# A change to a kernel

A Trainium2 kernel in Tile. Each change is traced through the code before it is run; then its result is given, and at the end why.

## The inputs

From the reference program:

~~~python
D_MODEL = 1024
BATCH = 1
SEQ = 256
DEPTH = 2
D_MIX = D_MODEL
DIFF_HEADS = 4
DIFF_HD = 32
DIL_HEADS = 4
DIL_HD = 64
DIL_PATTERNS = ((128, 1), (512, 4), (2048, 16))
MLA_HEADS = 4
MLA_Q_LORA = 384
MLA_KV_LORA = 128
MLA_NOPE = 64
MLA_ROPE = 32
MLA_V = 64
ROPE_THETA = 10000.0
SWA_HEADS = 4
SWA_KV_HEADS = 2
SWA_HD = 64
SWA_WINDOW = 128
Q_BLOCK = 128
BAND_BLOCK = 128
D_FF = 2816
N_EXPERTS = 8
TOP_K = 2
D_FF_EXPERT = 3584
MOE_BLOCK = 256
RMS_EPS = 1e-6
NEG_INF = -1e30
N_ALIBI = DIFF_HEADS + DIL_HEADS + SWA_HEADS
IN_WIDTHS = (
    DIFF_HEADS * 2 * DIFF_HD, DIFF_HEADS * 2 * DIFF_HD, DIFF_HEADS * 2 * DIFF_HD,
    DIL_HEADS * DIL_HD, DIL_HEADS * DIL_HD, DIL_HEADS * DIL_HD,
    MLA_Q_LORA, MLA_KV_LORA, MLA_ROPE,
    SWA_HEADS * SWA_HD, SWA_KV_HEADS * SWA_HD, SWA_KV_HEADS * SWA_HD,
)
IN_COLS = 2592
kernel_name = 'hybrid_parallel_heads_diff_dilated_mla_swa_moe'
_drawn_inputs = setup_inputs
def setup_inputs(seed: int = 0) -> dict:
    key = jax.random.key(seed)
    ks = jax.random.split(key, 24)
    n_dense = (DEPTH + 1) // 2
    n_moe = DEPTH // 2
    nrm = lambda k, shape, sc: jax.random.normal(k, shape, jnp.float32) * sc
    gain = lambda k, shape: 1.0 + 0.02 * jax.random.normal(k, shape, jnp.float32)
    return {
        'x': nrm(ks[0], (BATCH, SEQ, D_MODEL), 1.0),
        'attn_norm': gain(ks[1], (DEPTH, D_MODEL)),
        'w_in': nrm(ks[2], (DEPTH, D_MODEL, IN_COLS), D_MODEL ** -0.5),
        'w_out': nrm(ks[3], (DEPTH, D_MIX, D_MODEL), D_MIX ** -0.5),
        'diff_lambda': nrm(ks[4], (DEPTH, 4, DIFF_HD), 0.1),
        'diff_subln': gain(ks[5], (DEPTH, 2 * DIFF_HD)),
        'mla_q_norm': gain(ks[6], (DEPTH, MLA_Q_LORA)),
        'mla_w_uq': nrm(ks[7], (DEPTH, MLA_Q_LORA, MLA_HEADS * (MLA_NOPE + MLA_ROPE)), MLA_Q_LORA ** -0.5),
        'mla_kv_norm': gain(ks[8], (DEPTH, MLA_KV_LORA)),
        'mla_w_ukv': nrm(ks[9], (DEPTH, MLA_KV_LORA, MLA_HEADS * (MLA_NOPE + MLA_V)), MLA_KV_LORA ** -0.5),
        'swa_sinks': nrm(ks[10], (DEPTH, SWA_HEADS), 0.5),
        'ffn_norm': gain(ks[11], (DEPTH, D_MODEL)),
        'ffn_w1': nrm(ks[12], (n_dense, D_MODEL, D_FF), D_MODEL ** -0.5),
        'ffn_w3': nrm(ks[13], (n_dense, D_MODEL, D_FF), D_MODEL ** -0.5),
        'ffn_w2': nrm(ks[14], (n_dense, D_FF, D_MODEL), D_FF ** -0.5),
        'moe_router': nrm(ks[15], (n_moe, D_MODEL, N_EXPERTS), D_MODEL ** -0.5),
        'moe_w1': nrm(ks[16], (n_moe, N_EXPERTS, D_MODEL, D_FF_EXPERT), D_MODEL ** -0.5),
        'moe_w3': nrm(ks[17], (n_moe, N_EXPERTS, D_MODEL, D_FF_EXPERT), D_MODEL ** -0.5),
        'moe_w2': nrm(ks[18], (n_moe, N_EXPERTS, D_FF_EXPERT, D_MODEL), D_FF_EXPERT ** -0.5),
        'final_norm': gain(ks[19], (D_MODEL,)),
    }
def setup_inputs(seed=0):
    import zlib
    import numpy as np
    out = dict(_drawn_inputs(seed))
    spreads = {}
    factors = {'mla_q_norm': 8.0, 'mla_kv_norm': 2.954, 'final_norm': 2.841}
    for name, (base, spread) in spreads.items():
        noise = np.random.default_rng([zlib.crc32(name.encode()), seed]).standard_normal(out[name].shape)
        drawn = base * np.exp(spread * noise) if base else spread * noise
        out[name] = jnp.asarray(drawn.astype(out[name].dtype))
    for name, factor in factors.items():
        out[name] = (out[name] * factor).astype(out[name].dtype)
    return out
~~~

## The kernel

This version passes the check below. Parts that the changes do not touch are left out, as marked.

~~~python
import math
from contextlib import ExitStack
import numpy as np
import concourse.bass as bass
import concourse.tile as tile
from concourse import mybir
from concourse._compat import with_exitstack
import concourse._compat as _compat
def _quiet(msg, *args, **kwargs):
    pass
_compat.warn_once_per_call_stack = _quiet
_compat.log.warn_once_per_call_stack = _quiet
# ... lines 13 to 24 left out
S = 256
D = 1024
KC = 8
# ... lines 28 to 30 left out
FE = 3584
NJ = FE // 512
EPS = 1e-6
NEG = -1e30
UNIT = 2048
PIECE = 1024
WARM = 12
RING = 512
ONCE = ("g1", "yy")
RETIRE = {1: "g1", 3: "yy"}
FAR = 4096.0
CFG = (9, 5, 4)
MAHEAD = 4
TAHEAD = 2
SMALL = 2
C_QA, C_KA, C_VA, C_QB, C_KB, C_VB, C_CQ, C_CKV, C_KPE, C_QD, C_KD, C_VD = (
    0, 256, 512, 768, 1024, 1280, 1536, 1920, 2048, 2080, 2336, 2464)
def _chunks(w, cols):
    k = w.shape[0] // 128
    return w.reshape(k, 128, w.shape[1])[:, :, cols].transpose(1, 0, 2)
KINDS = "dlms"
ORDER = ("""
    p0 i0 j0 p1 i1 j1 p2 i2 j2 i3 p3 j3 cq0 cq1 ac cq2 rs cq3 cq c2 dk0 set cn dq0 dq1 rr dk1 dq dk c0 va0 va1 va2
    c1 va3 va u1 u0 r1 d00 sq0 r0 vb0 d00 d01 sq1 t10 d00 t00 t01 x00 x01 lq0 sq x10 d01 d00 d00 d10 vb1 d01 d10 d11
    lq1 d01 d00 d01 d10 t11 lq d11 d11 vb lk0 m00 d10 x11 sk0 m00 d11 d01 d10 d01 m00 d11 lk1 m10 d10 m00 lk d11 sk
    m01 d11 m11 m10 m10 m01 m10 m00 m01 m01 m11 s00 d11 m01 m11 s01 m10 d11 d01 m11 s00 m11 s00 d01 s00 s11 m01 m11
    wd1 m01 m11 s00 s01 s01 l00 s01 l00 l10 s11 s10 wd0 s10 s10 s01 s11 wm0 s10 s10 l00 l01 s11 s11 s01 l01 l11 l00
    s11 wm1 s01 l11 s11 l11 l01 l10 l00 l01 l10 l10 l01 ws0 l11 l10 l11 l01 l11 l11 l01 ws1 z0 a0 z1 q0 a1 e0 a2 q1
    e1 a3 e2 q2 f0 e3 f1 h0 q3 h1 fr
""", """
    cq0 ac cq1 cq2 rs cq3 cq c2 dk0 rr cn dq0 dk1 set va0 c1 c0 dq1 dk va1 va2 va3 dq va u1 r1 u0 r0 d00 sq0 vb0 t00
    d00 d01 sq1 t01 x00 sq d00 t10 x01 lq0 d01 d10 d00 d01 x10 vb1 d00 d10 d11 d10 lq1 vb t11 d01 d00 d01 m00 d10
    sk0 lq d11 d11 m00 d01 lk0 d11 x11 d10 m10 sk d11 d01 lk1 d10 m00 lk m00 d11 m01 d11 m10 m11 m10 m00 m01 m01 m10
    m01 m11 s01 m01 d11 d11 s00 m11 m10 d01 m11 s00 m11 s00 d01 s11 s00 m01 m01 m11 wd1 s00 m11 s01 s01 s01 s11 l00
    s10 wd0 l00 s01 s10 s10 s11 s10 l01 wm0 s10 s11 l10 l01 l00 s01 s11 l00 l11 s01 s11 wm1 l11 l10 l01 l11 s11 l00
    l01 l01 l10 l10 l11 ws0 l10 l11 l01 l11 l11 l01 ws1 z0 a0 a1 q0 e0 z1 a2 q1 q2 e1 a3 e2 e3 f0 f1 h0 q3 fr h1
""")
LAST = "l"
def _pieces(l):
    out = []
    for tok in ORDER[l].split():
        if tok[:-1] in ("cq", "va", "vb", "dq", "dk", "lq", "lk", "sq", "sk", "z") or tok[0] == "w":
            out.append(tok)
        elif tok in ("u0", "u1") and "up0" not in out:
            out += ["up0", "up1"]
    return out
def _layer_units(l):
    units = []
    for tok in _pieces(l):
        if units and len(units[-1]) < 2 and tok[:2] != "cq":
            units[-1].append(tok)
        else:
            units.append([tok])
    return units
def _piece_size(tok):
    return {"va": 832, "up": 768 if tok == "up0" else 896}.get(tok[:2], 1024)
def _t1_units():
    units = []
    for l in range(2):
        units += [[_piece_size(t) for t in u] for u in _layer_units(l)]
        if l == 0:
            units += [[1024, 1024]] * (3 * NF0 // 2)
    return units
def _pack_t1(w_in, w_out, w_uq, w_ukv, w1, w3, w2):
    sizes = [n for u in _t1_units() for n in u]
    units = [sum(u) for u in _t1_units()]
    starts = np.cumsum([0] + [128 * u for u in units]).tolist()
    out = np.empty(starts[-1], np.float32)
    where = []
    for i, u in enumerate(_t1_units()):
        o = 0
        for n in u:
            where.append((i, o, n))
            o += n
    done = [0]
    def put(p):
        i, o, n = where[done[0]]
        assert p.size == 128 * n, (p.shape, n)
        out[starts[i]:starts[i + 1]].reshape(128, units[i])[:, o:o + n] = p.reshape(128, n)
        done[0] += 1
# ... lines 111 to 117 stand in the diff
        if k == "va":
            c = np.concatenate([r(C_KPE, C_KPE + 32), r(C_VA, C_VA + 256), r(C_VD, C_VD + 128)])
            return _chunks(w, c)[:, 2 * i:2 * i + 2]
        if k == "vb":
            return _chunks(w, r(C_VB, C_VB + 256))[:, 4 * i:4 * i + 4]
        if k == "up":
            q = _chunks(w_uq[l], r(384))
            return q[:, 0:2] if i == 0 else np.concatenate([q[:, 2], _chunks(w_ukv[l], r(512))[:, 0]], axis=1)
        if k in ("dq", "dk", "lq", "lk", "sk"):
            c = {"dq": C_QA, "dk": C_KA, "lq": C_QB, "lk": C_KB, "sk": C_KD}[k] + 128 * i
            return _chunks(w, r(c, c + 128))
        if k == "sq":
            c = C_QD + 64 * i
            return _chunks(w, np.concatenate([r(c, c + 64), r(c + 128, c + 192)]))
        if k == "z":
            g = KINDS.index(LAST)
            return wo[:, 2 * g:2 * g + 2, 512 * i:512 * i + 512]
        return wo[:, 2 * KINDS.index(k[1]) + i]
    for l in range(2):
        for u in _layer_units(l):
            for tok in u:
                put(piece(l, tok))
        if l == 0:
            w2c = w2[0].reshape(NF0, 128, D).transpose(1, 0, 2)
            for i in range(NF0 // 2 + 1):
                for f in (2 * i, 2 * i + 1):
                    if f < NF0:
                        put(_chunks(w1[0], r(128 * f, 128 * f + 128)))
                        put(_chunks(w3[0], r(128 * f, 128 * f + 128)))
                for f in (2 * i - 2, 2 * i - 1):
                    if f >= 0:
                        put(w2c[:, f])
    assert done[0] == len(sizes)
    return out
def _pack_moe(w1, w3, w2):
    out = np.empty((E, NJ, 3, 128, 4096), np.float32)
    for e in range(E):
        for j in range(NJ):
            c = slice(512 * j, 512 * j + 512)
            out[e, j, 0] = w1[e][:, c].reshape(KC, 128, 512).transpose(1, 0, 2).reshape(128, 4096)
            out[e, j, 1] = w3[e][:, c].reshape(KC, 128, 512).transpose(1, 0, 2).reshape(128, 4096)
            out[e, j, 2] = w2[e][c].reshape(4, 128, D).transpose(1, 0, 2).reshape(128, 4096)
    out[-1, -1, 2] = w2[-1][512 * (NJ - 1):].reshape(4, 128, 2, 512).transpose(1, 2, 0, 3).reshape(128, 4096)
    return out
N_ATT = 256 + 12 * 256 + 2 * 64
N_CST = 128 + 128 + 64 + 128 + 10
def _slopes():
    s = 2.0 ** (-8.0 * (np.arange(12) + 1) / 12)
    return s[0::3].astype(np.float32), s[1::3].astype(np.float32), s[2::3].astype(np.float32)
def _consts():
    p = np.arange(128)[:, None]
    c = np.arange(256)[None, :]
    dist = 128 + p - c
    causal = np.where(dist >= 0, 0.0, NEG)
    near = (dist >= 0) & (dist <= 127)
    cnt = (dist >= 0) * ((dist <= 128) * 1.0 + (dist % 4 == 0) + (dist % 16 == 0))
    logc = np.log(np.maximum(cnt, 1.0))
    sa, sb, sd = (s.astype(np.float64) for s in _slopes())
    bias = [np.where(dist >= 0, -s * dist, NEG) for s in sa]
    bias += [np.where(cnt > 0, logc - s * dist, NEG) for s in sb]
    bias += [np.where(near, -s * dist, NEG) for s in sd]
    inv = np.float32(10000.0) ** (-np.arange(0, 32, 2, dtype=np.float32) / np.float32(32))
    ang = np.arange(256, dtype=np.float32)[:, None] * inv[None, :].astype(np.float32)
    cos = np.cos(ang).astype(np.float32).reshape(2, 128, 16).transpose(1, 0, 2)
    sin = np.sin(ang).astype(np.float32).reshape(2, 128, 16).transpose(1, 0, 2)
    rope = np.concatenate([cos, cos, -sin, sin], axis=2).reshape(128, 128)
    att = np.concatenate([causal] + bias + [rope], axis=1).astype(np.float32)
    assert att.shape[1] == N_ATT
    q = np.arange(128)[None, :]
    low = np.broadcast_to((np.arange(8)[None, :] < np.arange(8)[:, None]).reshape(1, 64), (128, 64))
    ids = np.concatenate([p - FAR, p + 128 - FAR, np.broadcast_to(128 * np.arange(8)[None, :] + 1, (128, 8))], axis=1)
    cst = np.concatenate([p == q, np.broadcast_to(q, (128, 128)), low, p < q, ids], axis=1).astype(np.float32)
    assert cst.shape[1] == N_CST
    return att, cst
P_QKV, P_LAM, P_SUB, P_SINK, P_FIN, P_MOE, N_PAR = 0, 1024, 1280, 1408, 1416, 2440, 3464
class Stream:
    def __init__(self, nc, pools, units, ahead, slots):
        self.nc = nc
        self.h_pool, self.l_pool = pools
        self.units = units
        self.pieces = [(i, o, n) for i, (_, ns) in enumerate(units)
                       for o, n in zip(np.cumsum([0] + ns[:-1]).tolist(), ns)]
        self.ahead = ahead
        self.slots = list(slots)
        self.until, self.retired = {}, []
        self.n_raw = self.n_split = self.n_get = 0
        self.raw, self.hl = {}, {}
# ... lines 205 to 208 left out
    def cut(u, a, b):
        m = (a + b) // 2
        return [slice(a, m), slice(m, b)] if u == 0 else [slice(a, b)]
# ... lines 212 to 216 left out
        self.slots = [s for s in self.slots if self.until.get(s) != name]
    def widen(self, slots, name=""):
# ... lines 219 to 221 left out
    def load_to(self, u):
        while self.n_raw <= min(u, len(self.units) - 1) and self.slots:
# ... lines 224 to 226 left out
            for sl in self.cut(self.n_raw, 0, sum(ns)):
                self.nc.sync.dma_start(t[:, sl], ap[:, sl])
            self.raw[self.n_raw] = t, slot
            self.n_raw += 1
    def split_to(self, p):
        nc = self.nc
        while self.n_split <= min(p, len(self.pieces) - 1):
# ... lines 234 to 238 left out
            for sl in self.cut(i, 0, n):
                nc.scalar.activation(h[:, sl], raw[:, sl], AF.Copy)
                nc.vector.tensor_sub(l[:, sl], raw[:, sl], h[:, sl].bitcast(F32))
# ... lines 242 to 258 left out
def trunk(ctx, tc, a, out, stop=None):
# ... lines 260 to 262 left out
    rawp = ctx.enter_context(tc.tile_pool(name="rawp", bufs=RAW, reuse_waits="tile"))
# ... lines 264 to 268 left out
    big = ctx.enter_context(tc.tile_pool(name="big", bufs=1, side="right", reuse_waits="tile"))
# ... lines 270 to 272 left out
        return rawp.tile([128, UNIT], F32, name="raw")
    def big_slot(tag):
        return lambda: big.tile([128, UNIT], F32, name="raw", tag=tag)
# ... lines 276 to 298 left out
    ps = psx.enter_context(tc.tile_pool(name="ps", bufs=1, space=PSUM, reuse_waits="tile"))
# ... lines 300 to 303 left out
        p = ps.tile([128, 512], F32, name="C")
# ... lines 305 to 312 left out
    for i in range(4):
        for sl in st.cut(i, 2 * i, 2 * i + 2):
            nc.sync.dma_start(xT[:, sl], a["xT"][:, sl])
# ... lines 316 to 338 left out
    def small_setup():
        lam_s = trp.tile([128, 2, 2, 32], F32, name="lam_s", tag="sqx")
        for l in range(2):
            for m in range(2):
                dve.tensor_mul(lam_s[:, l, m, :], lam_v[:, l, 2 * m, :], lam_v[:, l, 2 * m + 1, :])
            dve.tensor_scalar(subln[:, l, :], sub_v[:, l, :], 1.0 - lam_init[l], None, op0=ALU.mult)
# ... lines 345 to 349 left out
        dve.tensor_scalar(neg_sink, sink_v, -1.0, None, op0=ALU.mult)
    def rsqrt(ss, n, cols):
# ... lines 352 to 355 left out
        for i, v in enumerate(ns):
            dve.tensor_scalar(m[:, w * i:w * i + w], ss[:, w * i:w * i + w], 1.0 / v, EPS, op0=ALU.mult, op1=ALU.add)
# ... lines 358 to 363 left out
    def split_evac(h, l, src):
        act.activation(h, src, AF.Copy)
        dve.tensor_sub(l, src, h.bitcast(F32))
# ... lines 367 to 373 left out
    def residual(b, bank):
        c2 = slice(2 * b, 2 * b + 2)
        dve.tensor_add(xT[:, c2], bank.rearrange("p (c t) -> p c t", c=2), xT[:, c2])
    def enter(g, b):
        for i in (2 * b, 2 * b + 1):
            act.activation(xh[:, i], xT[:, i], AF.Copy, scale=gains[:, g, i:i + 1])
            dve.scalar_tensor_tensor(xl[:, i], xT[:, i], gains[:, g, i:i + 1], xh[:, i].bitcast(F32),
                                     op0=ALU.mult, op1=ALU.subtract)
# ... lines 382 to 391 left out
    def rstd_col(bank):
# ... lines 393 to 396 left out
        return rsqrt(p[:, 0:2], D, 2)
    def rstd_row(bank, rs):
        p = bank()
        for t in range(2):
            pe.transpose(p[:, 128 * t:128 * t + 128], rs[:, t:t + 1].to_broadcast([128, 128]), ident)
# ... lines 402 to 404 left out
    def accumulate(acc, wh, wl, rh, rl, kcs, chunks, first, last):
        for c in chunks:
            for i, (h, lo) in enumerate(zip(rh, rl)):
                o = acc[c // 2][:, 256 * (c % 2):256 * (c % 2) + 256]
                wsl = (slice(None), i, slice(128 * (c - chunks[0]), 128 * (c - chunks[0]) + 128))
# ... lines 410 to 430 left out
    def layer(l):
        at = ExitStack()
        ap = at.enter_context(tc.tile_pool(name=f"att{l}", bufs=1, side="right", reuse_waits="tile"))
        asm = at.enter_context(tc.tile_pool(name=f"asm{l}", bufs=1, side="right", reuse_waits="tile"))
        acc, b3, pob = bankA, bankB, bankC
        ac = ap.tile([128, N_ATT], F32, name="ac")
        causal = ac[:, 0:256]
        table = ac[:, 256:3328].rearrange("p (h k) -> p h k", h=12)
        rope = ac[:, 3328:3456].rearrange("p (t k) -> p t k", t=2)
        gm = ap.tile([128, 512], F32, name="gm", tag="pT", bufs=2)
# ... lines 441 to 458 left out
        def proj_T(name, scale=1.0, n_tiles=2):
# ... lines 460 to 470 left out
            def done():
                d = ap.tile([128, 2, 256], F32, name=name, tag="qk", bufs=4)
                dve.scalar_tensor_tensor(d[:, :n_tiles],
                                         box[0][:, :256 * n_tiles].rearrange("p (i t) -> p i t", t=256), scale,
                                         Rrow[:, None, :].to_broadcast([128, n_tiles, S]), op0=ALU.mult, op1=ALU.mult)
# ... lines 476 to 482 left out
        def c_squares():
            rs = v["rs"]
            v["c"], v["rc"] = [], []
            for t, p in enumerate(v["cq"]):
                c = ap.tile([128, 512], F32, name="cqn", tag="e", bufs=3)
                ss = asm.tile([128, 2], F32, name="mss", bufs=2)
# ... lines 489 to 493 left out
        def c_norm():
            rs = v["rs"]
            for t, p in enumerate(v["cq"]):
                r, c = v["rc"][t], v["c"][t]
                dve.tensor_scalar(r[:, 0:2], r[:, 0:2], rs[:, t:t + 1], None, op0=ALU.mult)
                dve.scalar_tensor_tensor(c[:, :384], p[:, :384], r[:, 0:1], gm[:, :384], op0=ALU.mult, op1=ALU.mult)
                dve.scalar_tensor_tensor(c[:, 384:], p[:, 384:], r[:, 1:2], gm[:, 384:], op0=ALU.mult, op1=ALU.mult)
        def done_va(outs):
            v["kpe"], v["va"], v["vd"] = [], [], []
            for t, p in enumerate(outs):
# ... lines 504 to 507 left out
                v["vd"].append(kv[:, 288:416])
        def done_vb(outs):
            v["vb"] = []
            for t, p in enumerate(outs):
                vb = ap.tile([128, 256], F32, name="vb", bufs=2)
                act.activation(vb, p, AF.Copy, scale=v["rs"][:, t:t + 1])
                v["vb"].append(vb)
        def lat(t):
# ... lines 516 to 518 left out
            ch = ap.tile([128, 4, 128], F32R, name="cTh", tag="pT", bufs=2)
            cl = ap.tile([128, 4, 128], F32R, name="cTl", tag="s", bufs=2)
            split_evac(ch, cl, p.rearrange("p (c t) -> p c t", c=4))
            v["cT", t] = ch, cl
        def bc(x, n=4):
            return x[:, None, :].to_broadcast([128, n, x.shape[-1]])
        def up(t):
            if "upw" not in v:
                v["upw"] = st.get(), st.get()
                v["vm"], v["mqk"] = {}, {}
# ... lines 529 to 537 left out
        def rotary(t):
# ... lines 539 to 541 left out
            v_ = ap.tile([128, 4, 64], F32, name="vm", bufs=2)
# ... lines 543 to 559 left out
            v["vm"][t] = v_.rearrange("p h d -> p (h d)")
            v["mqk"][t] = q_, k_
        def up_T(t, i):
# ... lines 563 to 566 left out
            for hh in range(4):
                pe.transpose(p[:96, 128 * hh:128 * hh + 128], v["mqk"][t][i][:, hh, :], ident)
# ... lines 569 to 572 left out
                           p[:96].rearrange("p (h t) -> p h t", h=4), AF.Copy, scale=(96 ** -0.5, 1.0)[i])
        oT_h = big.tile([128, KC, S], F32R, name="oTh", tag="oTh")
        oT_l = big.tile([128, KC, S], F32R, name="oTl", tag="oTl")
        po = []
        def w_out(g, k):
            first = not po
            if first:
                po.extend(acc() for b in range(4))
            h, lo = st.get()
            accumulate(po, h[:, None, :], lo[:, None, :], [oT_h[:, k]], [oT_l[:, k]], [k], range(KC), first, False)
        def w_last(c):
            g = KINDS.index(LAST)
            h, lo = (w.rearrange("p (k n) -> p k n", n=512) for w in st.get())
            accumulate(po, h, lo, [oT_h[:, 2 * g], oT_h[:, 2 * g + 1]], [oT_l[:, 2 * g], oT_l[:, 2 * g + 1]],
                       [2 * g, 2 * g + 1], range(4 * c, 4 * c + 4), False, True)
        for b in range(4):
            parts[f"i{b}"] = lambda b=b: enter(0, b)
            parts[f"p{b}"] = lambda b=b: st.split_to(b)
            parts[f"j{b}"] = lambda b=b: squares(b)
        proj_nat("cq", 2, 512, lambda outs: v.update(cq=outs))
        parts["rs"] = set_rs
        parts["rr"] = lambda: rstd_row(b3, v["rs"])
        parts["c2"] = c_squares
        parts["cn"] = c_norm
        parts["ac"] = lambda: nc.sync.dma_start(ac, a["att"])
        parts["set"] = small_setup
        proj_T("dq", 32 ** -0.5)
        proj_T("dk")
        proj_nat("va", 2, 416, done_va)
        for t in range(2):
            parts[f"c{t}"] = lambda t=t: lat(t)
            parts[f"u{t}"] = lambda t=t: up(t)
            parts[f"r{t}"] = lambda t=t: rotary(t)
            for i in range(2):
                parts[f"t{t}{i}"] = lambda t=t, i=i: up_T(t, i)
                parts[f"x{t}{i}"] = lambda t=t, i=i: up_evac(t, i)
        proj_T("sq", 0.125)
        proj_T("sk", n_tiles=1)
        proj_nat("vb", 4, 256, done_vb)
        proj_T("lq", 0.125)
        proj_T("lk")
        for g, kind in enumerate(KINDS):
            for i in range(2):
                parts[f"w{kind}{i}"] = lambda g=g, i=i: w_out(g, 2 * g + i)
        for c in range(2):
            parts[f"z{c}"] = lambda c=c: w_last(c)
        for b in range(4):
            parts[f"a{b}"] = lambda b=b: residual(b, po[b])
            parts[f"e{b}"] = lambda b=b: enter(2, b)
            parts[f"q{b}"] = lambda b=b: squares(b)
        for i in range(2):
            parts[f"f{i}"] = lambda i=i: gate_up(i, 0)
            parts[f"h{i}"] = lambda i=i: gate_up(i, 1)
        parts["fr"] = lambda: first_gu.append(rstd_col(pob))
        def soft(bank, w, bias, den, init):
            s = ap.tile([128, 512], F32, name="s", tag="s", bufs=2)
            e = ap.tile([128, 512], F32, name="e", tag="e", bufs=3)
            nm = asm.tile([128, 2], F32, name="nm", bufs=4)
            for i in range(2):
                sl = slice(i * w, i * w + w)
                dve.tensor_tensor_reduce(s[:, sl], bank[:, sl], bias(i), -1.0, init(i), ALU.add, ALU.min,
                                         nm[:, i:i + 1])
            def exp():
                for i in range(2):
                    sl = slice(i * w, i * w + w)
                    act.activation(e[:, sl], s[:, sl], AF.Exp, bias=nm[:, i:i + 1], scale=-1.0,
                                   accum_out=den[:, i:i + 1])
            return e[:, :2 * w].rearrange("p (i k) -> p i k", i=2), nm, exp
        def transposed(ev, kb):
            n = 2 * kb
            p = b3()
            for i in range(n):
                pe.transpose(p[:, 128 * i:128 * i + 128],
                             ev[:, i // kb, 128 * (i % kb):128 * (i % kb) + 128], ident)
            yield
            d = ap.tile([128, 512], F32, name="pT", tag="pT", bufs=2)
            act.activation(d[:, :128 * n], p[:, :128 * n], AF.Copy)
            return d[:, :128 * n].rearrange("p (i b q) -> p i b q", i=2, b=kb)
        def values(out, pT, hh, t, vals, vsl):
            for i, h in enumerate(hh):
# ... lines 653 to 658 stand in the diff
                pe.transpose(p[:, 128 * c:128 * c + 128], on[:, 128 * c:128 * c + 128], ident)
            yield
            sl = (slice(None), slice(2 * g, 2 * g + 2), slice(128 * t, 128 * t + 128))
            split_evac(oT_h[sl], oT_l[sl], p[:, :256].rearrange("p (c t) -> p c t", c=2))
        def h4(x):
# ... lines 664 to 669 stand in the diff
        def attend(g, t, b, score, vals, vsl, heads, bias, sinks=False):
            w = 128 * (t + 1)
            hs = heads[b]
            hh = range(4)[hs]
            bank = b3()
            for i, h in enumerate(hh):
                score(bank[:, i * w:(i + 1) * w], h, t, w)
            d = asm.tile([128, 4], F32, name="dn", bufs=4)
            ev, nm, exp = soft(bank, w, lambda i: bias(hh[i])[:, 256 - w:], d,
                          lambda i: neg_sink[:, l, hh[i]:hh[i] + 1] if sinks else 3e38)
            yield
            exp()
            if sinks:
# ... lines 683 to 704 stand in the diff
            hh = range(4)[odd_even[b]]
            pr = []
            for m in range(2):
                bank = b3()
                for i, h in enumerate(hh):
                    r0 = 64 * (h % 2) + 32 * m
                    pe.matmul(bank[:, i * w:(i + 1) * w], tok(qa[r0:r0 + 32, h // 2], t),
                              ka[r0:r0 + 32, h // 2, :w], start=True, stop=True, tile_position=(r0, 0))
                d = asm.tile([128, 4], F32, name="dn", bufs=4)
                ev, _, exp = soft(bank, w, lambda i: table[:, hh[i], 256 - w:], d, lambda i: 3e38)
                pr.append((ev, d, exp))
            yield
            for _, _, exp in pr:
                exp()
            yield
            (e1, d1, _), (e2, d2, _) = pr
            dve.reciprocal(d1[:, 0:2], d1[:, 0:2])
            dve.reciprocal(d2[:, 0:2], d2[:, 0:2])
            dve.tensor_scalar(d2[:, 0:2], d2[:, 0:2], neg_lam[:, l:l + 1], None, op0=ALU.mult)
            for i in range(2):
                dve.tensor_scalar(e2[:, i], e2[:, i], d2[:, i:i + 1], None, op0=ALU.mult)
                dve.scalar_tensor_tensor(e1[:, i], e1[:, i], d1[:, i:i + 1], e2[:, i], op0=ALU.mult, op1=ALU.add)
            yield
            pT = yield from transposed(e1, t + 1)
            if b == 0:
                held[0, t] = pob()
            out = held[0, t]
            yield
            values(out, pT, hh, t, v["va"], head)
            if b == 0:
                return
            on = ap.tile([128, 256], F32, name="on", bufs=2)
            sq = ap.tile([128, 256], F32, name="sqd")
            ss = asm.tile([128, 4], F32, name="dss", bufs=2)
            act.activation(on, out[:, :256], AF.Copy)
            act.activation(sq, on, AF.Square)
            yield
            dve.tensor_reduce(ss, h4(sq), AX, ALU.add)
            r = rsqrt(ss, 64, 4)
            dve.tensor_mul(h4(on), h4(on), subln[:, l, None, :].to_broadcast([128, 4, 64]))
            dve.tensor_mul(h4(on), h4(on), r[:, 0:4, None].to_broadcast([128, 4, 64]))
            yield
            yield from finish(0, t, on)
        def s_dil(o, h, t, w):
            r0 = 64 * (h % 2)
            pe.matmul(o, tok(v["lq"][r0:r0 + 64, h // 2], t), v["lk"][r0:r0 + 64, h // 2, :w], start=True, stop=True)
        def s_mla(o, h, t, w):
            pe.matmul(o, tok(v["mqT"][:, h], t), v["mkT"][:, h, :w], start=True, stop=True)
        def s_swa(o, h, t, w):
            r0 = 64 * (h // 2)
            pe.matmul(o, tok(v["sq"][r0:r0 + 64, h % 2], t), v["sk"][r0:r0 + 64, 0, :w], start=True, stop=True)
        def unit(g, t, b):
# ... lines 757 to 766 stand in the diff
        last_x = max(i for i, k in enumerate(order) if k in ("lk1", "lq1", "vb1", "sq1", "sk0", "va3"))
        last_m = max(i for i, k in enumerate(order) if k[0] == "m") + 1
        for i, k in enumerate(order):
            if l == 1 and i == last_x + 1:
                st.widen([big_slot("xh"), big_slot("xl")])
            if l == 1 and i == last_m:
                st.widen([big_slot("mqk")])
            if k in parts:
                if l == 0 or k != "set" and k[0] not in "eqfh":
                    parts[k]()
            else:
                if k not in alive:
                    alive[k] = unit(KINDS.index(k[0]), int(k[1]), int(k[2]))
                next(alive[k], None)
        at.close()
    def ffn0():
        with tc.tile_pool(name="ffn", bufs=1, side="right", reuse_waits="tile") as fp:
            mm = bankB
            rt = fp.tile([128, KC, E], F32, name="rt")
            tri = fp.tile([128, 202], F32, name="tri")
            nc.sync.dma_start(rt, a["router"])
            nc.sync.dma_start(tri, a["cst"][:, 256:458])
            dve.tensor_mul(rg, rt, gains[:, 3, :, None].to_broadcast([128, KC, E]))
            dve.tensor_copy(trib, tri[:, 64:192])
            dve.tensor_copy(ids, tri[:, 192:202])
            dve.tensor_copy(lowb, tri[:, 0:64].rearrange("p (e j) -> p e j", e=E))
            py = [bankA() for b in range(4)]
            hid = {}
            def g1(f):
                p = first_gu[0] if f == 0 else mm()
                for i in range(2) if f else ():
                    h, lo = st.get()
                    hv, lv = (w.rearrange("p (k n) -> p k n", n=128) for w in (h, lo))
                    o = p[:, 256 * i:256 * i + 256]
                    for k in range(KC):
                        pe.matmul(o, hv[:, k], xh[:, k], start=k == 0, stop=False)
                        pe.matmul(o, hv[:, k], xl[:, k], start=False, stop=False)
                        pe.matmul(o, lv[:, k], xh[:, k], start=False, stop=k == KC - 1)
                if f == 0:
                    return p
                if f == 1:
                    rstd_row(bankC, first_gu[-1])
                    gated(0, first_gu[0])
                gated(f, p)
            def gated(f, p):
                gu = fp.tile([128, 2, S], F32, name="gu", bufs=2)
                sg = fp.tile([128, S], F32, name="sg", bufs=2)
                th = fp.tile([128, S], F32R, name="th", bufs=4)
                tl = fp.tile([128, S], F32R, name="tl", bufs=4)
                dve.tensor_mul(gu, p.rearrange("p (i t) -> p i t", i=2), Rrow[:, None, :].to_broadcast([128, 2, S]))
                act.activation(sg, gu[:, 0], AF.Silu)
                dve.tensor_mul(sg, gu[:, 1], sg)
                act.activation(th, sg, AF.Copy)
                dve.tensor_sub(tl, sg, th.bitcast(F32))
                hid[f] = (th, tl)
            def g2(f):
                h, lo = st.get()
                th, tl = hid.pop(f)
                accumulate(py, h[:, None, :], lo[:, None, :], [th], [tl], [f], range(KC), f == 0, f == NF0 - 1)
            for i in range(NF0 // 2 + 1):
                if stop == "s0" and i == 2:
                    return
                for f in (2 * i, 2 * i + 1):
                    if f < NF0:
                        g1(f)
                for f in (2 * i - 2, 2 * i - 1):
                    if f >= 0:
                        g2(f)
            for b in range(4):
                residual(b, py[b])
                enter(1, b)
                squares(b)
    def moe():
        tr.close()
        mp = ctx.enter_context(tc.tile_pool(name="moe", bufs=1, reuse_waits="tile"))
        ms = ctx.enter_context(tc.tile_pool(name="moes", bufs=1, reuse_waits="tile"))
        dram = ctx.enter_context(tc.tile_pool(name="dram", bufs=1, space=bass.MemoryType.DRAM))
        x_rows = dram.tile([S, D], F32, name="x_rows")
        y_rows = dram.tile([(E - 1) * 128, D], F32, name="y_rows")
        def mp_slot(tag):
            return lambda: mp.tile([128, UNIT], F32, name="raw", tag=tag)
# ... lines 848 to 852 left out
        row = mp.tile([128, D], F32, name="row")
        nc.sync.dma_start(row, bcast(P_MOE, D))
        nat = [[bankA() for q in range(2)] for t in range(2)]
        xx = mp.tile([128, 2, D], F32, name="xx")
# ... lines 857 to 878 left out
        le = lg[:, :, :, None].to_broadcast(b4)
        lj = lg[:, :, None, :].to_broadcast(b4)
# ... lines 881 to 883 left out
        dve.tensor_mul(eq_, eq_, lowb[:, None].to_broadcast(b4))
# ... lines 885 to 890 left out
        all_ones = onesb.to_broadcast([128, 128])
# ... lines 892 to 900 left out
        def onehot(e):
            s = []
            for t in range(2):
                o = mp.tile([128, 128], F32, name="oh", bufs=4)
                dve.tensor_scalar(o, iota, pos[:, t, e:e + 1], mask[:, t, e:e + 1],
                                  op0=ALU.is_equal, op1=ALU.mult)
# ... lines 907 to 915 left out
        rs = rsqrt(ss, D, 2)
# ... lines 917 to 923 left out
        def x_out(t):
            xg = mp.tile([128, D], F32, name="xg")
# ... lines 926 to 928 left out
        def gates():
            for t in range(2):
                dve.tensor_scalar(lg[:, t], lg[:, t], rs[:, t:t + 1], None, op0=ALU.mult)
            gm = ms.tile([128, 2, 2], F32, name="gmx")
            dve.tensor_reduce(gm[:, 0], lg, AX, ALU.max)
            dve.tensor_tensor(gate, lg, gm[:, 0, :, None].to_broadcast([128, 2, E]), op=ALU.subtract)
# ... lines 935 to 937 left out
            dve.reciprocal(gm[:, 1], gm[:, 1])
            dve.tensor_tensor(gate, gate, gm[:, 1, :, None].to_broadcast([128, 2, E]), op=ALU.mult)
# ... lines 940 to 942 left out
        def places():
# ... lines 944 to 946 left out
            dve.tensor_tensor(w[0], pos[:, :, :n], ids[:, None, 2:2 + n].to_broadcast([128, 2, n]), op=ALU.add)
            dve.tensor_scalar(w[1], pos[:, :, :n], -0.5, None, op0=ALU.is_gt)
            dve.scalar_tensor_tensor(w[1], pos[:, :, :n], 127.5, w[1], op0=ALU.is_lt, op1=ALU.mult)
            for r in range(2):
                dve.scalar_tensor_tensor(w[2], rank[:, :, :n], float(r), w[1], op0=ALU.is_equal, op1=ALU.mult)
# ... lines 952 to 957 left out
            dve.tensor_scalar(far, sm, 0.5, FAR, op0=ALU.is_lt, op1=ALU.mult)
            dve.scalar_tensor_tensor(take, sm, -1.0, far, op0=ALU.add, op1=ALU.add)
        psx.close()
        ps = ctx.enter_context(tc.tile_pool(name="psm", bufs=1, space=PSUM, reuse_waits="tile"))
# ... lines 962 to 966 left out
        class Final:
# ... lines 968 to 971 left out
            def part(self, c, src):
                if c == 0:
                    both = mp.tile([128, 2, D], F32, name="g", tag=f"g{(E - 1) % 2}")
                    self.y = [both[:, t] for t in range(2)]
                sl = slice(512 * c, 512 * c + 512)
# ... lines 977 to 980 left out
                for t in range(2):
                    i, o = slice(2 * c + t, 2 * c + t + 1), slice(t, t + 1)
                    if c == 0:
                        dve.tensor_scalar(m[:, o], self.ss[:, i], 1.0 / D, EPS, op0=ALU.mult, op1=ALU.add)
                    else:
                        dve.scalar_tensor_tensor(m[:, i], self.ss[:, i], 1.0 / D, m[:, o], op0=ALU.mult, op1=ALU.add)
                        pool.tensor_tensor(m[:, o], m[:, i], half[:, o], op=ALU.pow)
                    dve.tensor_mul(y[t][:, sl], src[t], self.row[:, sl])
                if c == 1:
                    for t in range(2):
                        act.activation(y[t][:, :384], y[t][:, :384], AF.Copy, scale=m[:, t:t + 1])
                        dve.tensor_scalar(y[t][:, 384:], y[t][:, 384:], m[:, t:t + 1], None, op0=ALU.mult)
                        nc.sync.dma_start(out[128 * t:128 * t + 128], y[t])
        class Slots:
# ... lines 995 to 1000 left out
            def gather(self, ks, bank):
                p = bank()
                for c, k in enumerate(ks):
# ... lines 1004 to 1007 left out
            def gathered(self, ks):
                for half in range(2):
                    for c, k in enumerate(ks):
# ... lines 1011 to 1013 left out
                        else:
                            dve.scalar_tensor_tensor(self.gl[:, k], o, g, self.gh[:, k].bitcast(F32),
                                                     op0=ALU.mult, op1=ALU.subtract)
# ... lines 1017 to 1028 left out
            def fetch(self):
                self.xg = mp.tile([128, D], F32, name="xg")
# ... lines 1031 to 1038 left out
            def turned(self, q):
                if q == 0:
                    self.place()
                split_evac(self.gh[:, 4 * q:4 * q + 4], self.gl[:, 4 * q:4 * q + 4],
# ... lines 1043 to 1050 left out
        def experts(half, st):
# ... lines 1052 to 1062 left out
            def hidden(e, j):
# ... lines 1064 to 1067 left out
                def evac():
# ... lines 1069 to 1074 left out
                    split_evac(th, tl, p.rearrange("p (c t) -> p c t", c=4))
                    TT[e, j] = th, tl
                st.defer(1, evac)
            def g1(e, j, first, second):
# ... lines 1079 to 1083 left out
                def gated():
                    hd = mp.tile([128, 512], F32, name="hd")
                    dve.scalar_tensor_tensor(hd, pu, G[e].rsl, sg, op0=ALU.mult, op1=ALU.mult)
                    HT[e, j] = hd
                st.defer(1, gated)
            def g2(e, j, extra):
                if j == 0:
                    Y[e] = [mm(), mm()]
                for i in range(4):
                    h, lo = st.get()
                    th, tl = TT[e, j]
                    for s in range(2):
                        c, k = (i // 2, 2 * (i % 2) + s) if (e, j) == steps[-1] else (s, i)
                        sl = slice(512 * s, 512 * s + 512)
                        mm3(Y[e][c], th[:, k], tl[:, k], h[:, sl], lo[:, sl], j + k == 0, j == NJ - 1 and k == 3)
                    for fn in extra.get(i, ()):
                        fn()
                if j == NJ - 1 and e < E - 1:
                    ys = mp.tile([128, D], F32, name="yy")
# ... lines 1103 to 1113 left out
            def collect():
                for t in range(2):
                    yg.append(big.tile([128, 2, D], F32, name="yg", tag=("oTh", "oTl")[t]))
# ... lines 1117 to 1121 left out
            def add(t, r):
                dve.scalar_tensor_tensor(x[t], yg[t][:, r], share[:, r, t:t + 1], x[t], op0=ALU.mult, op1=ALU.add)
# ... lines 1124 to 1142 left out
            for i, (e, j) in enumerate(steps):
# ... lines 1144 to 1150 left out
                if (e, j) == (E - 1, 0):
                    final_row = mp.tile([128, D], F32, name="row")
                    nc.sync.dma_start(final_row, bcast(P_FIN, D))
# ... lines 1154 to 1181 left out
            yy = mp.tile([128, 2, D], F32R, name="yy")
            yh, yl = yy[:, 0], yy[:, 1]
            YS[E - 1] = yh, yl
            def half_in(c):
                st.split_to(len(st.pieces) - 1)
                sl = slice(512 * c, 512 * c + 512)
                act.activation(yh[:, sl], Y[E - 1][c], AF.Copy, scale=G[E - 1].share)
                dve.scalar_tensor_tensor(yl[:, sl], Y[E - 1][c], G[E - 1].share, yh[:, sl].bitcast(F32),
                                         op0=ALU.mult, op1=ALU.subtract)
            def half_out(c):
                sl = slice(512 * c, 512 * c + 512)
                p = [(tp, acc)[c]() for t in range(2)]
                if c:
                    for t in range(2):
                        pe.matmul(p[t], ident, x[t][:, sl], start=True, stop=False)
                for v, first in ((yh, c == 0), (yl, False)):
                    for t in range(2):
                        pe.matmul(p[t], tok(G[E - 1].sT, t), v[:, sl], start=first, stop=v is yl)
                if c == 0:
                    for t in range(2):
                        dve.tensor_add(x[t][:, sl], p[t], x[t][:, sl])
                st.flush()
                fin.part(c, p if c else [v[:, sl] for v in x])
# ... lines 1205 to 1239 left out
_NAMES = ['x', 'attn_norm', 'w_in', 'w_out', 'diff_lambda', 'diff_subln', 'mla_q_norm', 'mla_w_uq', 'mla_kv_norm',
          'mla_w_ukv', 'swa_sinks', 'ffn_norm', 'ffn_w1', 'ffn_w3', 'ffn_w2', 'moe_router', 'moe_w1', 'moe_w3',
          'moe_w2', 'final_norm']
def host_arrays(v):
# ... lines 1244 to 1247 left out
    par[P_LAM:P_LAM + 256] = v['diff_lambda'].reshape(-1)
    par[P_SUB:P_SUB + 128] = v['diff_subln'].reshape(-1)
    par[P_SINK:P_SINK + 8] = v['swa_sinks'].reshape(-1)
    par[P_FIN:P_FIN + D] = v['final_norm']
    par[P_MOE:P_MOE + D] = v['ffn_norm'][1]
    gains = np.concatenate([v['attn_norm'], v['ffn_norm']], axis=0)
    att, cst = _consts()
    return {
        "xT": np.ascontiguousarray(v['x'].reshape(S, KC, 128).transpose(2, 1, 0)),
        "gains": np.ascontiguousarray(gains.reshape(4, KC, 128).transpose(2, 0, 1)),
        "wt1": _pack_t1(v['w_in'], v['w_out'], v['mla_w_uq'], v['mla_w_ukv'], v['ffn_w1'], v['ffn_w3'], v['ffn_w2']),
        "wmoe": _pack_moe(v['moe_w1'][0], v['moe_w3'][0], v['moe_w2'][0]),
        "router": np.ascontiguousarray(v['moe_router'][0].reshape(KC, 128, E).transpose(1, 0, 2)),
# ... lines 1261 to 1264 left out
def kernel(**inputs):
    import concourse.bacc as _bacc
    from concourse.bass_utils import run_bass_kernel_spmd as _run
# ... lines 1268 to 1271 left out
    out = nc.dram_tensor("out", (S, D), F32, kind="ExternalOutput").ap()
# ... lines 1273 to 1275 left out
    return r.results[0]["out"].reshape(1, S, D)
~~~

## The check

Each version is built for the chip and then run in the instruction-level simulator with its race detector on. The run must end, and the outputs must be finite and agree with the reference within bounds. A version can fail by a data race, a semaphore race, a deadlock, NaN or inf, wrong values, a read of memory that it has not written, or a refusal by the build. The simulator fills memory that was never written with NaN and refuses most reads of bytes that still belong to an earlier tile. Tile gives a tile its slot at its first write; tiles of one tag take their slots in the order in which the code first writes them, while other ready work may be reordered; a deadlock over slots is found when the kernel is built. The race detector takes semaphore waits and drains, with what follows from them, as order. Queue order serves between TensorE's matmuls and transposes, except in the row-tile case below; on another engine it does not order a compute instruction's write after an earlier compute instruction's read, whatever the distance. It also counts as data races, when nothing orders them, two engines on one PSUM bank and 32-partition quadrant, reads included; two matmuls from different row tiles of one tiling mode into one bank and quadrant; and two Pool instructions in which different Q7 cores both read or both write the same 16 partitions, the cores being counted from each operand's start partition. A wait on an engine's compute instruction covers its earlier compute instructions. Most reads of SBUF or PSUM bytes last written under another tensor's name are refused, padding included.

## Change 1, to the kernel above

~~~diff
--- before.py
+++ after.py
@@ -111,7 +111,7 @@
     r = np.arange
     def piece(l, tok):
         w = w_in[l]
-        wo = w_out[l].reshape(8, 128, D).transpose(1, 0, 2)
+        wo = w_out[l].reshape(16, 64, D)[[*range(12), 12, 14, 13, 15]].reshape(8, 128, D).transpose(1, 0, 2)
         k, i = tok[:-1], int(tok[-1])
         if k == "cq":
             return _chunks(w, r(C_CQ, C_CQ + 512))[:, 2 * i:2 * i + 2]
@@ -653,6 +653,11 @@
                 for kb in range(t + 1):
                     pe.matmul(out[:, 64 * h:64 * h + 64], pT[:, i, kb, :], vals[kb][:, vsl(h)],
                               start=kb == 0, stop=kb == t)
+        def values_T(out, pT, hh, t, vals, pair):
+            for i, h in enumerate(hh):
+                for kb in range(t + 1):
+                    pe.matmul(out[:, 128 * h:128 * h + 128], vals[kb][:, pair(h)], pT[:, i, kb, :],
+                              start=kb == 0, stop=kb == t)
         def finish(g, t, on):
             p = b3()
             for c in range(2):
@@ -664,6 +669,8 @@
             return x.rearrange("p (h d) -> p h d", h=4)
         def head(h):
             return slice(64 * h, 64 * h + 64)
+        def two(h):
+            return slice(128 * (h // 2), 128 * (h // 2) + 128)
         odd_even = (slice(0, 4, 2), slice(1, 4, 2))
         in_order = (slice(0, 2), slice(2, 4))
         held = {}
@@ -683,22 +690,27 @@
                 dve.tensor_tensor(d[:, 2:4], sink_v[:, l, hs], nm, op=ALU.add)
                 act.activation(d[:, 2:4], d[:, 2:4], AF.Exp)
             yield
+            if sinks:
+                dve.tensor_add(d[:, 0:2], d[:, 0:2], d[:, 2:4])
+            dve.reciprocal(d[:, 0:2], d[:, 0:2])
+            for i in range(2):
+                dve.tensor_scalar(ev[:, i], ev[:, i], d[:, i:i + 1], None, op0=ALU.mult)
             pT = yield from transposed(ev, t + 1)
             if b == 0:
-                den = asm.tile([128, 4], F32, name="den", bufs=3)
-                held[g, t] = den, pob()
-            den, out = held[g, t]
-            if sinks:
-                dve.tensor_add(d[:, 0:2], d[:, 0:2], d[:, 2:4])
-            dve.reciprocal(den[:, hs], d[:, 0:2])
+                held[g, t] = pob()
+            out = held[g, t]
             yield
-            values(out, pT, hh, t, vals(), vsl)
+            values_T(out, pT, hh, t, vals(), vsl)
             if b == 0:
                 return
-            on = ap.tile([128, 256], F32, name="on", bufs=2)
-            dve.tensor_mul(h4(on), h4(out[:, :256]), den[:, :, None].to_broadcast([128, 4, 64]))
             yield
-            yield from finish(g, t, on)
+            o4 = out.rearrange("p (c j t) -> p c j t", c=2, j=2)
+            if sinks:
+                o4 = out.rearrange("p (j c t) -> p c j t", c=2, j=2)
+            for j in range(2):
+                own = slice(64 * j, 64 * j + 64)
+                sl = (own, slice(2 * g, 2 * g + 2), slice(128 * t, 128 * t + 128))
+                split_evac(oT_h[sl], oT_l[sl], o4[own, :, j])
         def diff(t, b):
             qa, ka = v["dq"], v["dk"]
             w = 128 * (t + 1)
@@ -757,10 +769,10 @@
             if g == 0:
                 return diff(t, b)
             if g == 1:
-                return attend(1, t, b, s_dil, lambda: v["vb"], head, odd_even, lambda h: table[:, 4 + h])
+                return attend(1, t, b, s_dil, lambda: v["vb"], two, odd_even, lambda h: table[:, 4 + h])
             if g == 2:
-                return attend(2, t, b, s_mla, lambda: v["vm"], head, in_order, lambda h: causal)
-            return attend(3, t, b, s_swa, lambda: v["vd"], lambda h: head(h // 2), in_order,
+                return attend(2, t, b, s_mla, lambda: v["vm"], two, in_order, lambda h: causal)
+            return attend(3, t, b, s_swa, lambda: v["vd"], lambda h: slice(0, 128), in_order,
                           lambda h: table[:, 8 + h], sinks=True)
         alive = {}
         order = ORDER[l].split()
~~~

### Trace

**Step 1. The hunks in order.**
- `wo` in `_pack_t1`: rows of `w_out[l]`, cut into 16 blocks of 64, have blocks 13 and 14 exchanged. Host only.
- New `values_T`: per head, `vals` is stationary and `pT` moving, into `out[:, 128h:128h+128]` of a bank C tile.
- New `two(h)`: a 128-column slice.
- `attend`: the reciprocal of `d` is applied to `ev` before `transposed`. Tag `den` goes, and so do `on` and `finish` for g = 1, 2, 3. One yield follows `values_T`, then two `split_evac` calls into halves of `oT_h`/`oT_l`.
- `unit`: the column functions become `two`, `two` and `slice(0, 128)`.

**Step 2. Shapes of `values_T`.** Stationary `vals[kb][:, pair(h)]` is [128 keys, 128], moving `pT[:, i, kb, :]` is [128 keys, 128 queries], and the output is [128 value columns, 128 queries]. Four heads take 4·128 = 512 fp32 columns, exactly one 2 KiB bank. `vb` and `vm` have 256 columns, and `two(3)` = 128:256 fits. `vd` is `kv[:, 288:416]`, 128 columns, so `slice(0, 128)` fits. Both operands stay F32. Contraction is over keys, as before.

**Step 3. Do the start flags destroy another head?** For t=1, b=0, g=1 (heads 0, 2): head 0 kb=0 start, kb=1 stop, then head 2 kb=0 start, kb=1 stop. Later b=1 does heads 1 and 3. The Trainium skill's page on PSUM states that a first matmul clears bits over the whole bank but leaves data. Each group has stopped in issue order before the next starts, and matmuls complete in program order, so finished columns survive.

**Step 4. Which rows hold which head, g = 1 and 2?** Column block h holds both heads of pair h//2; head h's own values lie in rows 64·(h%2). `"p (c j t) -> p c j t"` gives h = 2c+j, and `o4[own, :, j]` takes rows 64j for both c. Destination is chunk 2g+c, rows 64j. The old transpose of `on` put head 2c+j there too: h=3 goes to c=1, rows 64..127. Equal.

**Step 5. g = 3.** Head h uses KV head h//2, so its rows are 64·(h//2). `"p (j c t) -> p c j t"` gives h = 2j+c. Chunk 6 gets heads 0 (rows 0..63) and 2 (64..127); chunk 7 gets 1 and 3. Does the weight follow? Blocks 12, 14, 13, 15 make packed chunk 6 = heads 0, 2 and chunk 7 = heads 1, 3. `"ws0"`/`"ws1"` read `wo[:, 6]` and `wo[:, 7]`, matching `w_out(g, 2 * g + i)`. Both layers use the same `piece`. Chunks 0..5, which include z's 2 and 3, are unchanged. The list index is ordinary for a NumPy array; the conversion lines of `host_arrays` are left out.

**Step 6. Normalising early.** `exp()` writes `e` and `d[:, 0:2]`; with sinks, ACT writes `d[:, 2:4]` in the same step. After the yield, DVE adds, takes the reciprocal and scales `ev[:, 0]`, `ev[:, 1]`, each [128, w] with a [128, 1] scalar. Then PE transposes `ev`. A per-query factor on the exponentials equals one on the output, for each head's own row i. Same-engine RAW through `d` needs a semaphore by the skill's VectorE page; these are tile accesses outside any critical section, so the framework places the waits. Tag `dn` (4 slots) is released earlier than before, and `e` keeps its last reader, the transposes.

**Step 7. Operands of the evacuation.** `o4[own, :, j]` is [64, 2, 128] in PSUM; the destination is [64, 2, 128] in SBUF. Both start at partition 0 or 64. `tensor_sub` has one PSUM input and one SBUF input, so the one-PSUM-input limit holds. Every row and column read was written by full 128-row matmuls, so there is no NaN from the unused diagonal halves either. ACT reads first; DVE of the same j needs `h`, so it follows. ACT at j=1 is in quadrants 2 and 3 while DVE at j=0 is in 0 and 1, which the skill allows within one bank.

**Step 8. How long is bank C held?** The tile is written with `ps.tile([128, 512], F32, name="C")` in a pool of `bufs=1`: one slot. Previously the last read came in the fifth `next` of b=1; now it comes in the sixth. Counting layer 0's tokens:
- m00(5) writes C; m01(5) is its last matmul; then m10(5) writes the next C; only later comes m01(6), the evacuation.
- s00(5), s01(5), then s10(5), then s01(6).
- l00(5), l01(5), then l10(5), then l01(6).

So in code order two C tiles now overlap, where the old maximum was one. Is that a deadlock?

**Step 9. Following the wait.** m10(5)'s matmul needs the release of m0's tile, which needs m01(6): one ACT and one DVE instruction per half. Their inputs are the matmuls of m01(5), earlier in code than m10(5), and their outputs are `oTh`/`oTl`, already holding slots. They first-write no new tile, so no tag order binds them behind m10(5). They are ready work and may be scheduled ahead, which frees C. m10 meanwhile holds one of two `pT` slots, but m01(6) wants no `pT` and no bank B. The same holds for s01(6), which needs only s01(5), and l01(6), which needs only l01(5). No cycle; only a stall.

**Step 10. Layer 1.** m00(5), m01(5), m10(5), m01(6): same shape. s00(5) follows m11(6). s01(5), s10(5), s01(6): same. l00(5) follows s11(6). In each case b=1's values precede the next tile's first write. The diff units still read `out` in the step of `values`, so their lifetime is unchanged.

**Step 11. Reads of `oT`.** The evacuation now runs at the sixth token, the old one at the seventh; the seventh `next(alive[k], None)` does nothing. In layer 0, wm0 follows m01(6) and m11(6), ws0 follows s01(6) and s11(6), and z0 follows l01(6) and l11(6). No chunk is read unwritten. With `finish` gone for three kinds, bank B is asked for less often. `on`, `head`, `h4` and `values` remain for `diff`.

**Step 12. Weighing.** Head layout, weight permutation, flags and operand rules close. The riskiest new access is the delayed read of the single-slot bank C tile past the next tile's first write; `split_evac(oT_h[sl], oT_l[sl], o4[own, :, j])` depends only on earlier matmuls, which closes it. Remaining risk lies in the slot scheduler and the unseen host conversion. The forecast is a pass.

Verdict before the run: it passes the check (chance of passing: 86 in 100).

### Result

The version deadlocked.

~~~text
DeadlockException: Deadlock detected!
Tile raw_1337 (needed by I-1338, InstDMACopy from kernel.py::228) is waiting for a slot of tag 'raw' (without tag= or offset=, a tile's tag is its name) of pool 'rawp' (bufs=9); all of that tag's slots are held by raw_1067, raw_393, raw_470, raw_504, raw_551, raw_624, raw_722, raw_837, raw_961.
Tile C_1161 (needed by I-1205, InstMatmult from kernel.py::659) is waiting for a slot of tag 'C' (without tag= or offset=, a tile's tag is its name) of pool 'ps' (bufs=1); all of that tag's slots are held by C_1108.
If the tiles on a line above must be live at the same time, raise bufs= for their tag or give some of them another tag.
  line 1285, in kernel: with tile.TileContext(nc) as tc:
~~~

## Trying a fix

C_1161, first written by I-1205 in `values_T` (line 659), waits for C_1108, in a pool of `bufs=1`. Recounted: m00(4) makes C_1108, m10(4) makes C_1161; m01(5) ends C_1108's matmuls, and m10(5) issues I-1205 before m01(6) evacuates C_1108. Step 8 saw this overlap; step 9 wrongly relied on m01(6) overtaking. Between them d01(8) issues PE transposes and d01(9) their ACT evacuation. Likely PE waits at I-1205, ACT behind d01(9); the message does not show that link. raw_1337 (I-1338, line 228) is later and likely stalls in consequence. The added `yield` after `values_T` set it off. With one slot for `C`, a repair that does not rely on a later-coded read overtaking must place C's last read before the next first write. Removing that yield covers m, s and l in both layers; a second C slot would need PSUM.

~~~diff
--- before.py
+++ after.py
@@ -704,5 +704,4 @@
             if b == 0:
                 return
-            yield
             o4 = out.rearrange("p (c j t) -> p c j t", c=2, j=2)
             if sinks:
~~~

The two `split_evac` calls now follow the second head pair's matmuls in the same token, where the old output multiplication stood, so no next C tile is first written before them: one C tile live, as before. `oTh` and `oTl` are first written earlier, at m01(5) instead of d11(9); an unseen user of those slots could object. Transposed values, permutation and rounding have not yet run. Those risks look small beside the closed overlap. Chance of passing: 87 in 100.

The patched version passed the check.

The pass bears out that the overlap of two `C` tiles made the deadlock: the patch takes away only the `yield` that put the read after the next tile's first write. The inner chain, given as likely, is not shown separately, and the patched version was not run on a chip. The patch cures the fault and keeps transposed values, early normalising and the weight order. It gives up the step between values and evacuation. `diff` already reads `out` where it writes it, so the printed code shows no other place to mend.

## Why change 1 failed

The deciding rule, from the message with the code: tiles live at once need that many slots, and `C` has one. A last read coded after the next tile's first write frees the slot in time only if nothing that it has to wait for stands behind that write. Coding the read before that write, or giving the tag another slot as the message offers, removes that need; so the try's "must" was too strong. Before the change, `tensor_mul` read `out` in the same token as `values`, so two `C` tiles did not overlap in attention.

On a chip. The build stops while the instructions are being ordered, so no program exists and nothing reaches a chip.

The trace in hindsight. Step 9 went wrong. Step 8 had found the overlap at `m`, `s` and `l`, but step 9 closed it with "They are ready work and may be scheduled ahead, which frees C." That ready work may be reordered was taken as a promise that it will be. Only the data dependencies and tags of `m01`'s sixth token were tested, not the instructions coded between it and the blocked matmul.

Step 9 also called `oTh` and `oTl` "already holding slots". In code their first write in that layer is `d11`'s ninth token, after `m10`'s fifth.

Step 9's "No cycle; only a stall", step 10's reliance on matmul order alone, and step 12's claim that dependence on earlier matmuls "closes it" fall together. Steps 3 to 5, on start flags, head layout and weight order, hold: the patched version keeps those lines and passed.

To carry over. When a change moves a tile's last read later, list the first writes and last reads of its tag in code order; with interleaved generators, list the tokens. If more tiles of the tag are then live than it has slots, a deadlock is possible: the scheduler may pull the read ahead, but a forecast should not rely on it.
